# A change to a kernel

A Trainium2 kernel in raw Bass. Each change is traced through the code before it is run; then its result is given, and at the end why.

## The inputs

From the reference program:

~~~python
D_MODEL = 1024
BATCH = 1
SEQ = 2048
DEPTH = 1
DEC_BATCH = 8
DEC_SEQ = 8
PAST_LEN = 4096
PAGE_SIZE = 128
HEAD_DIM = 64
N_HEADS = D_MODEL // HEAD_DIM
SWA_HEADS = N_HEADS // 2
GDN_HEADS = N_HEADS - SWA_HEADS
SWA_KV_HEADS = 2
GQA_GROUP = SWA_HEADS // SWA_KV_HEADS
WINDOW = 128
ATTN_SCALE = HEAD_DIM ** -0.5
GDN_DK = HEAD_DIM
GDN_DV = HEAD_DIM
CONV_W = 4
GDN_CHUNK = 64
N_GROUPS = 8
EXPERTS_PER_GROUP = 8
N_EXPERTS = N_GROUPS * EXPERTS_PER_GROUP
TOP_K_IN_GROUP = 2
D_EXPERT = D_MODEL // 4
MOE_BLOCK = 128
EPS = 1e-6
SWA_Q = SWA_HEADS * HEAD_DIM
SWA_KV = SWA_KV_HEADS * HEAD_DIM
GDN_QK = GDN_HEADS * GDN_DK
GDN_V = GDN_HEADS * GDN_DV
GDN_CONV_CH = 2 * GDN_QK + GDN_V
D_MIX = SWA_Q + GDN_V
IN_SPLITS = (SWA_Q,
             SWA_Q + SWA_KV,
             SWA_Q + 2 * SWA_KV,
             SWA_Q + 2 * SWA_KV + GDN_CONV_CH,
             SWA_Q + 2 * SWA_KV + GDN_CONV_CH + GDN_V,
             SWA_Q + 2 * SWA_KV + GDN_CONV_CH + GDN_V + GDN_HEADS)
~~~

The reference program's inputs, by name, type and shape:

~~~text
x_prompt: float32 [1, 2048, 1024]
x_sample: float32 [8, 8, 1024]
cache_swa_k: float32 [1, 8, 128, 2, 64]
cache_swa_v: float32 [1, 8, 128, 2, 64]
state_gdn_conv: float32 [1, 8, 3, 1536]
state_gdn: float32 [1, 8, 8, 64, 64]
norm_mix: float32 [1, 1024]
w_in: float32 [1, 1024, 2832]
swa_sinks: float32 [1, 8]
gdn_conv_w: float32 [1, 4, 1536]
gdn_A_log: float32 [1, 8]
gdn_dt_bias: float32 [1, 8]
gdn_norm_w: float32 [1, 64]
w_out: float32 [1, 1024, 1024]
norm_ffn: float32 [1, 1024]
w_router_group: float32 [1, 1024, 8]
b_router_group: float32 [1, 8]
w_router_expert: float32 [1, 1024, 64]
b_router_expert: float32 [1, 8, 8]
w_exp_gate: float32 [1, 64, 1024, 256]
w_exp_up: float32 [1, 64, 1024, 256]
w_exp_down: float32 [1, 64, 256, 1024]
norm_final: float32 [1024]
~~~

## The kernel

This version passes the check below. Parts that the changes do not touch are left out, as marked.

~~~python
import math
from contextlib import ExitStack
import numpy as np
import concourse.bass as bass
from concourse import mybir
F32 = mybir.dt.float32
I32 = mybir.dt.int32
U32 = mybir.dt.uint32
ALU = mybir.AluOpType
ACT = mybir.ActivationFunctionType
AX = mybir.AxisListType.X
P = 128
D = 1024
SEQ = 2048
NT = SEQ // P
ABSENT = 1 << 20
DB, DT = 8, 8
# ... lines 18 to 20 left out
H = 8
HD = 64
KVH = 2
W = 128
CW = 4
CC = 3 * H * HD
QKV = H * HD + 2 * KVH * HD
ZAB = H * HD + 2 * H
DIN = QKV + CC + ZAB
KC = D // P
NG, EPG = 8, 8
NE = NG * EPG
NR = NG + NE
DE = D // 4
# ... lines 35 to 40 left out
PLACES = TILES
# ... lines 42 to 46 left out
def constants():
# ... lines 48 to 71 left out
    row = np.arange(P)
    seq = 2 * np.arange(DB // 2)[None, :] + row[:, None] // HD
    key, tok = np.arange(W + NS), row % DT
    at = key[None, None, :] - W
# ... lines 76 to 85 left out
    room = PLACES * P * np.arange(NE)
# ... lines 87 to 99 left out
ROUTE_MIX = ROUTE["live"].stop
# ... lines 101 to 103 left out
        self.eng, self.sem, self.base, self.n = eng, sem, 0, 0
# ... lines 105 to 114 left out
    def sb(self, name, shape, dt=F32):
        return self.enter_context(self.nc.sbuf_tensor(self.prefix + name, shape, dt))
# ... lines 117 to 145 left out
def rows(ap, i, n=P):
    return ap[bass.ds(i * P, n), :]
class Count:
    def __init__(self, sem, n=1, short=None):
        self.sem, self.n = sem, n
        self.short = n if short is None else short
    def after(self, eng, t, k=None):
        if t >= 0:
            here = self.short if t == SAMPLES else self.n
            lost = self.n - self.short if t > SAMPLES else 0
            eng.wait_ge(self.sem, self.n * t - lost + (here if k is None else min(k, here)))
def project_in(nc, A, S, room_out):
# ... lines 158 to 177 stand in the diff
        return NJ * s + sum(1 for i in range(min(n, NJ)) if job_at(s, i)[0])
    xs = A["x_sample"].rearrange("b t d -> (b t) d")
    xp = A["x_prompt"][0]
    w_in = A["w_in"][0].rearrange("(c p) n -> p c n", p=P)
    with Phase(nc, "p1_") as ctx:
        sb, sem = ctx.sb, ctx.sem
        on = Once(ctx)
        two = range(2)
        def count(name, n=1):
            return Count(sem(name), n)
# ... lines 188 to 190 left out
        heads, rscale = sb("heads", [P, 2, 32]), sb("rscale", [P, 1])
# ... lines 192 to 204 left out
        s_ext = room_x[:, 3 * D - 12 * DB * (DT + CW - 1):].rearrange("p (c b t) -> p c b t", c=12, b=DB)
# ... lines 206 to 209 left out
        ss, ms, rstd = ([sb(f"{n}{b}", [P, 1]) for b in two] for n in ("ss", "ms", "rstd"))
        xt = [sb("xt0", [P, KC, SN]), room_out[:, KC * H * HD:].rearrange("p (c n) -> p c n", c=KC)]
# ... lines 212 to 219 stand in the diff
        win = [sb(f"win{b}", [P, SN]) for b in two]
        zst, vst = [sb(f"zst{b}", [P, H * HD]) for b in two], [sb(f"vst{b}", [P, KVH * HD]) for b in two]
        us = sb("us", [P, 3, H * HD])
        kvst = [us[:, b, :] for b in range(3)]
        last_k = win[1]
        kp, last3 = sb("kp", [P, KVH * HD]), sb("last3", [(CW - 1) * CC // P, P])
# ... lines 226 to 236 stand in the diff
        turned, xt_vec, xt_act = count("turned", 2), count("xt_vec"), count("xt_act")
        acc_done = count("acc_done")
        freed_act, freed_vec = count("freed_act"), count("freed_vec")
        tail_kept = count("tail_kept")
# ... lines 241 to 252 stand in the diff
                  (WV, WAB, "qkv", WC)]
        MOVES = sum(max(lo, 512 * g) < min(hi, 512 * (g + 1)) for g in range(6) for lo, hi, _, _ in PIECES)
# ... lines 255 to 257 left out
        def columns(lo, hi):
            if WZ <= lo and hi <= WV:
                return w_gate[:, :, lo - WZ:hi - WZ]
            assert hi <= WZ or lo >= WV
            return w[:, :, lo:hi] if hi <= WZ else w[:, :, lo - H * HD:hi - H * HD]
        def freed(eng, n):
            if n >= 0:
                before = sum(ON_ACT[i] for i in range(n + 1))
                if ON_ACT[n]:
                    eng.wait_ge(freed_act.sem, before)
# ... lines 268 to 274 stand in the diff
                if t >= 4:
                    turned.after(sp, t - 4 if t < 6 else t - 2)
                sp.dma_start(x_at(t)[0:n_rows(t)], rows(xp, t) if t < NT else xs).then_inc(
# ... lines 278 to 285 left out
            at, wd = LOADS[0]
            sp.dma_start(columns(at, at + wd), w_in[:, :, SOURCE[at]:SOURCE[at] + wd]).then_inc(w_loaded[at], 16)
            sp.dma_start(taps_in, A["gdn_conv_w"][0].rearrange("k (c p) -> (k c) p", p=P)).then_inc(on["w_conv_in"], 16)
            sp.dma_start(rscale[:], A["c_rscale"]).then_inc(on["later_in"], 16)
            sp.dma_start(heads[:].rearrange("p u h -> p (u h)"), A["c_heads"]).then_inc(on["later_in"], 16)
            sp.dma_start(y[:, 0:2, :].rearrange("p c (b j) -> p (c b) j", b=4), A["cache_swa_k"][0].rearrange("b j h d -> j b (h d)")
# ... lines 292 to 302 stand in the diff
            sp.dma_start(conv_s[:, 0:CW - 1, :], A["state_gdn_conv"][0]).then_inc(on["misc_out"], 16)
            sp.wait_ge(on["cache_turned"], 2)
            sp.dma_start(S["kct"], y[:, 2:4, :].rearrange("p c n -> p (c n)")).then_inc(on["cache_out"], 16)
            sp.wait_ge(on["zeroed"], 1)
            for n in two:
                sp.dma_start(S["ak"][n][:, 0:W], zero[:]).then_inc(on["misc_out"], 16)
            sp.dma_start(S["av"][0:W, :], zero[:]).then_inc(on["misc_out"], 16)
            ids = S["ids"].rearrange("r c -> (r c)").rearrange("(p n) -> p n", p=P)
            for n in range(9):
                sp.dma_start(ids[:, 121 * n:121 * (n + 1)], zero[:, 0:121]).then_inc(on["misc_out"], 16)
# ... lines 313 to 328 left out
            def store_mixed():
# ... lines 330 to 337 left out
                for u in two:
                    sp.dma_start(S["kv"][SEQ:NTOK, 512 * u:512 * (u + 1)], s_kv[u * NS:(u + 1) * NS]).then_inc(on["s_out"], 16)
            def root_chain(s, step):
                if step == 0:
                    sums_kept.after(sp, s)
                    for g in range(4):
                        sp.dma_start(S["sums"][s, g], sums[32 * g:32 * g + 4]).then_inc(on["sums_out"], 16)
                elif step == 1:
                    sp.wait_ge(on["sums_out"], 64 * (s + 1))
                    sp.dma_start(roots[:], S["sums"][s].rearrange("g h (b n) -> (g h b) n", b=8)
                                 ).then_inc(on["roots_in"], 16)
                elif step == 2:
# ... lines 350 to 368 stand in the diff
                    if s == ST - 1 and n == 1:
# ... lines 370 to 391 stand in the diff
                        freed(sp, index(s, n))
                        if m < 4:
                            sp.dma_start(S["aq"][:, m, cols], win[b][:]).then_inc(win_out[b], 16)
                        else:
                            at = slice(W + s * SN, W + (s + 1) * SN)
# ... lines 397 to 399 left out
                    if kind == "gate":
                        t = 4 * s + k
                        freed(sp, index(s, n))
                        sp.dma_start(rows(S["z"], t), zst[t % 2][:]).then_inc(z_out[t % 2], 16)
                    if kind == "values":
# ... lines 405 to 425 stand in the diff
            sp.wait_ge(on["cache_out"], 16)
            sp.wait_ge(on["s_out"], 16 * 6)
            sp.wait_ge(kq_out, 16 * 8 * ST)
            for b in two:
                sp.wait_ge(win_out[b], 16 * sum(3 if m == 4 else 1 for s in range(ST) for m in range(5)
                                                if win_users(s, m) % 2 == b))
                sp.wait_ge(z_out[b], 16 * (NT - len(LATER)) // 2)
                sp.wait_ge(v_out[b], 16 * NT // 2)
            for b in range(3):
                sp.wait_ge(kv_out[b], 16 * len(range(b, 8 * ST, 3)))
# ... lines 436 to 473 left out
        def _(act):
# ... lines 475 to 488 left out
            def fill(s, i, c, job):
# ... lines 490 to 495 left out
                nc.scalar.copy(ext[q % 3][:, 0:CW - 1], tails[:, c, :]).then_inc(on["tail_taken"], 1)
                acc_done.after(act, job)
                nc.scalar.copy(ext[q % 3][:, CW - 1:], ps[:, job % 4, :]).then_inc(freed_act.sem, 1)
                act.wait_ge(on["tail_taken"], q + 1)
                freed(act, job)
                nc.scalar.copy(tails[:, c, :], ext[q % 3][:, SN:]).then_inc(tail_kept.sem, 1)
            def tanh(q, c):
                summed_taps.after(act, q)
                silu_done.after(act, q - 2)
                nc.scalar.activation(th[q % 2][:], y[:, c, :], ACT.Tanh, scale=0.5).then_inc(tanh_done.sem, 1)
# ... lines 506 to 512 stand in the diff
                act.wait_ge(v_out[b], 16 * (t // 2))
                nc.scalar.copy(vst[b][:], ps[:, job % 4, 0:KVH * HD])
                nc.scalar.copy(ab[:, t, :], ps[:, job % 4, KVH * HD:KVH * HD + 2 * H]).then_inc(freed_act.sem, 1)
            def back(s, k):
                at = 8 * s + k
                back_turned.after(act, at)
                act.wait_ge(kv_out[at % 3], 16 * (at // 3))
                if s == ST - 1:
                    act.wait_ge(on["us_out"], 16 * MOVES)
                    act.wait_ge(on["ab_in"], 16)
                nc.scalar.mul(kvst[at % 3], ps[:, BACK_BANK[k % 3], :], 0.5).then_inc(back_act.sem, 1)
            def turned_sample(step):
                act.wait_ge(on["s_turns"], step + 1)
                eight = ps[:, 7, :].rearrange("p (c b t) -> p c b t", b=DB, t=DT)
                if step == 0:
# ... lines 528 to 531 left out
                    nc.scalar.copy(s_ak, ps[:, 7, 7 * NS:]).then_inc(on["s_turned"], 1)
# ... lines 533 to 546 left out
            def sample_sums():
                act.wait_ge(on["s_sums"], 1)
                nc.scalar.copy(s_root, ps[0:NS, 7, 0:2 * H]).then_inc(on["s_sums_kept"], 1)
            def sample_back():
                act.wait_ge(on["s_backs"], 1)
                nc.scalar.copy(s_kv[0:NS], ps[0:NS, 7, :]).then_inc(on["s_back_kept"], 1)
# ... lines 553 to 557 left out
            for s in range(ST):
                for n in range(NJ + 1):
                    job = index(s, n)
                    kind, k = job_at(s, n)
                    before, kb = JOBS[n - 1] if n else ("", 0)
                    if n in SQUARE_AT and 4 * s + 4 + SQUARE_AT[n] < TILES:
                        square(4 * s + 4 + SQUARE_AT[n])
                    if n in TURN_AT and 4 * s + 4 + TURN_AT[n] < TILES:
                        evacuate_x(4 * s + 4 + TURN_AT[n])
                    if s == ST - 1 and n in TURNED_AT:
# ... lines 568 to 575 stand in the diff
                        sample_back()
                    if s == ST - 1 and n in SAMPLE_AT and SAMPLE_AT[n] < 2:
                        g = SAMPLE_AT[n]
                        act.wait_ge(on["sampled"], g + 1)
                        for b in range(3):
                            act.wait_ge(kv_out[b], 16 * len(range(b, 8 * s, 3)))
                        if g == 0:
# ... lines 583 to 585 left out
                            nc.scalar.copy(us[NS:P, 0, :], ps[NS:P, 7, :]).then_inc(on["us_ready"], 1)
                        else:
                            nc.scalar.copy(us[:, 1, :], ps[:, 7, :]).then_inc(on["us_ready"], 1)
                    if kind == "conv":
                        fill(s, n, k, job)
                    if s == 0 and n == 1:
                        act.wait_ge(on["cache_turns"], 2)
                        nc.scalar.copy(y[:, 3, :], ps[:, 7, :]).then_inc(on["cache_turned"], 1)
                    if before == "conv":
# ... lines 595 to 616 stand in the diff
            def norm(t):
                b, r = t % 2, n_rows(t)
# ... lines 619 to 625 left out
            def convolve(s, i, c, job):
# ... lines 627 to 634 left out
                for k in range(1, CW):
                    taps_own.after(dve, q, k)
                    ins = stt(y[:, c, :], src[:, k:k + SN], w_conv[:, c, k:k + 1], y[:, c, :], ALU.mult, ALU.add)
                    ins.then_inc(summed_taps.sem if k == CW - 1 else taps_own.sem, 1)
            def silu(q, c):
                tanh_done.after(dve, q)
                stt(y[:, c, :], th[q % 2][:], 1.0, y[:, c, :], ALU.add, ALU.mult).then_inc(silu_done.sem, 1)
            def window(s, m, job):
                b = win_users(s, m) % 2
# ... lines 644 to 658 stand in the diff
                back_turned.after(dve, at)
                dve.wait_ge(kv_out[at % 3], 16 * (at // 3))
                nc.vector.tensor_copy(kvst[at % 3], ps[:, BACK_BANK[k % 3], :]).then_inc(back_vec.sem, 1)
# ... lines 662 to 668 stand in the diff
                nc.vector.tensor_scalar_mul(xg[:, :, H:], ab[:, :, H:], -1.0).then_inc(on["xg_ready"], 1)
                dve.wait_ge(on["xg_ready"], 2)
                stt(eg, xg, -1.0, xg, ALU.mult, ALU.max).then_inc(on["abs_ready"], 1)
            def gate_rates():
                dve.wait_ge(on["log_ready"], 1)
                stt(eg, xg, 0.0, eg, ALU.max, ALU.add).then_inc(on["soft_ready"], 1)
                dve.wait_ge(on["soft_ready"], 1)
                dve.wait_ge(on["rate_ready"], 1)
                stt(gb[:, :, 0:H], eg[:, :, 0:H], -1.0, bc(log_rate[:], [P, TILES, H], 1), ALU.mult, ALU.mult
                    ).then_inc(on["gb_ready"], 1)
                nc.vector.tensor_scalar_mul(gb[:, :, 2 * H:], eg[:, :, H:], -1.0).then_inc(on["gb_ready"], 1)
# ... lines 680 to 697 left out
            def sample_wide():
                dve.wait_ge(on["s_rooted"], 1)
# ... lines 700 to 707 stand in the diff
            norm(0)
            for t in range(4):
# ... lines 710 to 716 left out
            for s in range(ST):
                for n in range(NJ + 1):
                    job = index(s, n)
                    kind, k = job_at(s, n)
                    before, kb = JOBS[n - 1] if n else ("", 0)
                    if n in NORM_AT and 4 * s + 4 + NORM_AT[n] < TILES:
                        norm(4 * s + 4 + NORM_AT[n])
                    if n in TURN_AT and 4 * s + 4 + TURN_AT[n] < TILES:
# ... lines 725 to 735 stand in the diff
                        for b in range(3):
                            dve.wait_ge(kv_out[b], 16 * len(range(b, 8 * s, 3)))
                        nc.vector.tensor_copy(us[0:NS, 2, :], ps[0:NS, 7, :]).then_inc(on["us_ready"], 1)
                        wd = DIN - 5 * 512
                        nc.vector.tensor_copy(us[NS:P, 2, 0:wd], ps[NS:P, 7, 0:wd]).then_inc(on["us_ready"], 1)
                    if s == 0 and n == 4:
                        dve.wait_ge(on["cache_out"], 16)
                    if kind == "conv":
                        convolve(s, n, k, job)
                    if s == 0 and n == 1:
                        dve.wait_ge(on["cache_turns"], 1)
# ... lines 747 to 770 stand in the diff
            def turn(t):
                r = n_rows(t)
                normed.after(pe, t)
                if t >= 8 and t % 4 == 0:
                    back_vec.after(pe, t - 5)
# ... lines 776 to 781 left out
            def channels(s, at, job, first):
                if first:
                    pe.wait_ge(w_loaded[max(a for a, wd in LOADS if a <= at)], 16)
# ... lines 785 to 789 left out
            def tokens(s, j, at, wd, job, first):
                if first:
                    pe.wait_ge(w_loaded[at], 32 if at == WV else 16)
                freed(pe, job - 4)
                for c in range(KC):
                    ins = mm(ps[:, job % 4, 0:wd], xt[s % 2][:, c, j * P:(j + 1) * P], columns(at, at + wd)[:, c],
                             start=(c == 0), stop=(c == KC - 1))
                ins.then_inc(acc_done.sem, 1)
            def add_squares(s, u):
                sq_done.after(pe, 8 * s + 7 - 4 * u)
# ... lines 800 to 806 stand in the diff
                if k < 4:
                    silu_done.after(pe, 12 * s + 11)
                else:
                    scaled.after(pe, 2 * s)
                if k == 0:
                    back_vec.after(pe, 4 * s - 1)
                elif k < 3:
                    (xt_vec if k == 1 else xt_act).after(pe, min(4 * s + 7, TILES - 1))
                elif k < 7:
                    back_act.after(pe, 4 * s + k - 3)
                else:
                    back_vec.after(pe, 4 * s + k - 7)
                if s == ST - 1:
                    pe.wait_ge(on["s_back_kept"], 2)
                j = k % 4
                for c in range(4):
                    ins = tr(ps[:, BACK_BANK[k % 3], c * P:(c + 1) * P], y[:, (8 if k < 4 else 4) + c, j * P:(j + 1) * P], ident[:])
                ins.then_inc(back_turned.sem, 1)
# ... lines 825 to 886 left out
            tr(ps[:, 6, 0:CW * CC // P], taps_in, ident[0:CW * CC // P, 0:CW * CC // P]).then_inc(on["taps_turned"], 1)
            for s in range(ST):
                xt_vec.after(pe, 4 * s + 3)
                xt_act.after(pe, 4 * s + 3)
                for n in range(NJ + 1):
                    job = index(s, n)
                    if n in TURN_AT and 4 * s + 4 + TURN_AT[n] < TILES:
                        turn(4 * s + 4 + TURN_AT[n])
                    if n in SUMS_AT:
                        add_squares(s, SUMS_AT[n])
                    if s == ST - 1 and n in SAMPLE_AT:
                        sample(SAMPLE_AT[n])
                    if s == ST - 1 and n in TURNED_AT:
# ... lines 900 to 913 stand in the diff
                        tr(ps[0:(CW - 1) * CC // P, 6, P:2 * P], tails[:].rearrange("p c t -> p (c t)"), ident[:]
                           ).then_inc(on["kp_turned"], 1)
# ... lines 916 to 924 left out
                    kind, k = job_at(s, n)
                    if kind:
# ... lines 927 to 930 left out
                        else:
                            at, wd = (WZ, H * HD) if kind == "gate" else (WV, KVH * HD + 2 * H)
                            tokens(s, k, at, wd, job, s == 0)
class Signal:
    def __init__(self, sem, n, ahead=1):
        self.sem, self.n, self.ahead = sem, n, ahead
    def back(self, i, d):
        return self.n * (i + (1 + self.ahead - d))
# ... lines 939 to 957 left out
        self.sums, self.tops = sums[:, 0:n], cut(tops, 0, (n, NG + 1))
# ... lines 959 to 964 left out
        self.both = cut(both, 0, (n + 1, NE))
        self.bias, self.route = bias, route
# ... lines 967 to 1030 left out
    both = c.both.rearrange("p t e -> p (t e)")
    mm(out[:, 0:(n + 1) * NE], upto[:], both, start=True, stop=False)
    for d in range(1, n + 1):
        ins = mm(out[:, d * NE:(n + 1) * NE], ones[:], both[:, 0:(n + 1 - d) * NE], start=False, stop=(d == n))
    return ins
def mix_prompt(nc, A, S, O, K):
    GH, KV = H * HD, KVH * HD
    NL = len(STEPS)
    NQ, SI = NT + 1, SAMPLES
    with Phase(nc, "p3_") as ctx:
        sb, sem = ctx.sb, ctx.sem
        on = Once(ctx)
        two = range(2)
        def count(name, n=1, short=None):
            return Count(sem(name), n, short)
# ... lines 1046 to 1053 left out
        upto, after, ones = (sb(n, [P, P]) for n in ("upto", "after", "ones"))
# ... lines 1055 to 1063 left out
        kv = [sb(f"kv{b}", [P, 2, H, HD]) for b in two]
# ... lines 1065 to 1068 left out
        th = sb("th", [P, H, HD])
# ... lines 1070 to 1105 left out
        bias, route = keys_flat[:, 6 * NE:6 * NE + NR], keys_flat[:, 6 * NE + NR:6 * NE + NR + ROUTE_MIX]
# ... lines 1107 to 1118 left out
        ps = ctx.psum([P, 8, 512], "ps")
# ... lines 1120 to 1167 left out
        for name, cache, at in (("k", A["cache_swa_k"], GH), ("v", A["cache_swa_v"], GH + KV)):
# ... lines 1169 to 1397 left out
        def _(act):
            def four(bank):
                return ps[:, bank, :].rearrange("p (h t) -> p h t", h=4)
            def pair_decays(t):
                if t == SI:
# ... lines 1403 to 1405 left out
                    src, bias = ps[:, 2:4, :].rearrange("p a (h t) -> p (a h) t", h=4), gates[:, NT, 2 * H:]
                else:
                    limited.after(act, t)
                    src, bias = dec, g_bias[:, data(t), :]
# ... lines 1410 to 1572 left out
            for t in range(NQ):
                front, back, far = t + 1 < NQ, t > 0, t > 1
# ... lines 1575 to 1610 left out
        def _(dve):
# ... lines 1612 to 1666 left out
            def sample_terms():
                b = SI % 2
                scale = bc(es[0:NS, 0:H], [NS, H, HD], 2)
# ... lines 1670 to 1687 left out
            def state_terms(t):
# ... lines 1689 to 1692 left out
                scale = bc(e_up[:, data(t), :].rearrange("p (m a) -> p a m", a=2), [P, 2, 4, HD], 3)
# ... lines 1694 to 1787 left out
            def window_output(t):
                pv_done.after(dve, t)
                proj_done.after(dve, t - 2)
                if t == SI:
                    heads = ps[:, 7, 0:4 * NS].rearrange("p (b j a t) -> p a j b t", b=DB, j=2, a=2)
# ... lines 1793 to 1847 left out
            sums = ps[:, 6, 0:NT * H].rearrange("p (t h) -> p t h", t=NT)
# ... lines 1849 to 1864 left out
            for g in two:
                heads = slice(4 * g, 4 * g + 4)
# ... lines 1867 to 1869 left out
            for t in range(NQ):
                front, back, far = t + 1 < NQ, t > 0, t > 1
# ... lines 1872 to 1953 left out
        def _(pe):
            mm, tr = nc.tensor.matmul, nc.tensor.transpose
            def pair_sums(t):
# ... lines 1957 to 1966 left out
                for k in range(4):
                    for n in two:
                        row = n * HD + 4 * data(t) + k
# ... lines 1970 to 2100 left out
            def scores(t, g):
# ... lines 2102 to 2109 left out
                if t == SI:
                    flat = aq[b][:].rearrange("p m t -> p (m t)")
                    for d in range(4 * g, 4 * g + 4):
                        for v in two:
                            row, at = 64 * (d % 2) + 32 * v, d // 2 % 2 * (W + NS)
# ... lines 2115 to 2262 left out
            for t in range(NQ):
                front, back, far = t + 1 < NQ, t > 0, t > 1
# ... lines 2265 to 2353 left out
def moe(nc, A, S, O, K):
# ... lines 2355 to 2359 left out
    wg, wu, wd = A["w_exp_gate"][0], A["w_exp_up"][0], A["w_exp_down"][0]
    yp = O["y_prompt"][0]
    ys = O["y_sample"].rearrange("b t d -> (b t) d")
    with Phase(nc, "p5_") as ctx:
        sb, sem = ctx.sb, ctx.sem
        on = Once(ctx)
# ... lines 2366 to 2371 left out
        two = range(2)
# ... lines 2373 to 2390 left out
        th = [cut(y_arena, b * DE, (DE,)) for b in two]
# ... lines 2392 to 2403 left out
        bias = work[:, 8 * D:8 * D + NR]
# ... lines 2405 to 2434 left out
        ps = ctx.psum([P, 8, 512])
        gate_in, up_in, down_in = ([sem(f"{n}{b}_in") for b in ring] for n in ("gate", "up", "down"))
# ... lines 2437 to 2528 left out
        def _(pool):
# ... lines 2530 to 2542 left out
            def gather_listed(j, b, arrived):
# ... lines 2544 to 2547 left out
                def step(k):
# ... lines 2549 to 2604 left out
            def step(i, b):
# ... lines 2606 to 2631 left out
        def _(act):
            act.wait_ge(on["shifted"], 1)
            nc.scalar.activation(last.ex, last.ex, ACT.Exp).then_inc(on["exps"], 1)
            def gate(j, b):
                act.wait_ge(gu_done.sem, gu_done.all(j))
                act.wait_ge(mid_ready.sem, mid_ready.back(j, 2))
                nc.scalar.activation(th[b], ps[:, 2 + b, 0:DE], ACT.Tanh, scale=0.5).then_inc(th_ready.sem, 1)
# ... lines 2639 to 2683 left out
        def _(dve):
# ... lines 2685 to 2736 left out
            step, k = 1, 0
            while step < NE:
                own(nc.vector.tensor_copy(cum[1 - k][:, 0:step], cum[k][:, 0:step]))
                own(tt(cum[1 - k][:, step:], cum[k][:, step:], cum[k][:, 0:NE - step], ALU.add))
                step, k = 2 * step, 1 - k
# ... lines 2742 to 2758 left out
            def gate(j, b):
                dve.wait_ge(th_ready.sem, th_ready.all(j))
                dve.wait_ge(midt_ready.sem, midt_ready.back(j, 2))
                nc.vector.scalar_tensor_tensor(mid[b], th[b], 1.0, ps[:, 2 + b, 0:DE], ALU.add, ALU.mult
                                               ).then_inc(mid_own.sem, 1)
                dve.wait_ge(mid_own.sem, mid_own.all(j))
                nc.vector.scalar_tensor_tensor(mid[b], mid[b], 0.5, ps[:, 2 + b, DE:], ALU.mult, ALU.mult
                                               ).then_inc(mid_ready.sem, 1)
# ... lines 2767 to 2805 left out
            def scale(t):
                c, o, r = t % len(kept), t % OB, n_rows(t)
                dve.wait_ge(on["rs_ready"], t + 1)
                nc.vector.scalar_tensor_tensor(out[o][0:r], out[o][0:r], rs[c][0:r], gain[0:r], ALU.mult, ALU.mult
                                               ).then_inc(on["out_ready"], 1)
# ... lines 2811 to 2904 left out
def build(nc, A, O):
    S = scratch(nc)
    with Phase(nc, "k_") as keep:
        room = keep.sb("room", [P, KC * D])
        project_in(nc, A, S, room)
        K = {"room": room, "ident": keep.sb("ident", [P, P])}
# ... lines 2911 to 2925 left out
def kernel(**inputs):
# ... lines 2927 to 2934 left out
    for name, a in named.items():
        arrays[f"in_{name}"] = a
        A[name] = nc.dram_tensor(f"in_{name}", a.shape, mybir.dt.from_np(a.dtype), kind="ExternalInput").ap()
# ... lines 2938 to 2942 left out
~~~

## The check

Each version is built for the chip and then run in the instruction-level simulator with its race detector on. The run must end, and the outputs must be finite and agree with the reference within bounds. A version can fail by a data race, a semaphore race, a deadlock, NaN or inf, wrong values, a read of memory that it has not written, or a refusal by the build. The simulator fills memory that was never written with NaN and refuses most reads of bytes that still belong to an earlier tile.

## Change 1, to the kernel above

~~~diff
--- before.py
+++ after.py
@@ -158,20 +158,27 @@
     WK, WC, WZ, WV = H * HD, H * HD + KVH * HD, H * HD + KVH * HD + CC, 2 * H * HD + KVH * HD + CC
     WAB = WV + KVH * HD
     ST, SN = 4, SEQ // 4
-    JOBS = [("conv", c) for c in (4, 5, 6, 7, 0, 1, 2, 3, 8, 9, 10, 11)] + [("window", m) for m in range(5)]
-    JOBS += [("values", 0), ("gate", 0), ("values", 1), ("values", 2), ("gate", 1), ("values", 3), ("gate", 2), ("gate", 3)]
+    WINDOWS = (4, 0, 1, 2, 3)
+    JOBS = [("conv", c) for c in (4, 5, 6, 7, 0, 1, 2, 3, 8, 9, 10, 11)] + [("values", k) for k in range(4)]
+    JOBS += [("window", m) for m in WINDOWS] + [("gate", k) for k in range(4)]
     NJ = len(JOBS)
     TURN_AT, SQUARE_AT, NORM_AT = {2: 0, 4: 1, 6: 2, 8: 3}, {0: 0, 2: 1, 4: 2, 6: 3}, {1: 0, 3: 1, 5: 2, 7: 3}
     SQUARES = {2: (0,), 3: (1,), 4: (2,), 5: (3,), 8: (4, 5), 9: (6, 7)}
-    SUMS_AT, KEEP_AT, KEYS_AT, QUERIES_AT, BACK_AT = {7: 1, 11: 0}, 12, 18, 20, 17
-    ROOTS = {13: 0, 14: 1, 15: 2, 16: 3, 19: 4}
+    SUMS_AT, KEEP_AT, SCALE_AT = {7: 1, 11: 0}, 11, 17
+    STORE_AT = {18: (0, 1), 19: (2, 3)}
+    ROOTS = {11: (0,), 12: (1,), 16: (2, 3)}
+    BACKS = {17 + k: (k,) for k in range(8)}
+    LAST_BACKS = {17 + k: (2 * k, 2 * k + 1) for k in range(4)}
     SAMPLE_AT, LAST_AT = {3: 0, 4: 1, 5: 2}, 18
-    TURNED_AT, CONV_AT, SAMPLE_SUMS_AT, WIDE_AT, SAMPLE_BACK_AT = {6: 0, 7: 1, 8: 2}, 9, 13, 14, 17
-    LAST_VALUES = JOBS.index(("values", 3))
+    TURNED_AT, CONV_AT, SAMPLE_SUMS_AT, WIDE_AT, SAMPLE_BACK_AT = {6: 0, 7: 1, 8: 2}, 9, 11, 12, 16
+    SPREAD_AT, SAMPLE_SCALE_AT, MIXED_AT = 15, 14, 17
+    LAST_VALUES, FIRST_WINDOW = JOBS.index(("values", 3)), JOBS.index(("window", WINDOWS[0]))
     BACK_BANK = [7, 4, 5]
     LATER = [("gate", k) for k in range(4)]
     def job_at(s, n):
         return JOBS[n] if n < NJ and not (s == ST - 1 and JOBS[n] in LATER) else ("", 0)
+    def backs_at(s, n):
+        return (LAST_BACKS if s == ST - 1 else BACKS).get(n, ())
     ORDER = [job_at(s, n)[0] for s in range(ST) for n in range(NJ) if job_at(s, n)[0]]
     ON_ACT = [k in ("conv", "values") for k in ORDER]
     def index(s, n):
@@ -212,8 +219,9 @@
         ext = [sb(f"ext{b}", [P, CW - 1 + SN]) for b in range(3)]
         tails = sb("tails", [P, CC // P, CW - 1])
         y = sb("y", [P, CC // P, SN])
-        th = [sb(f"th{b}", [P, SN]) for b in two]
-        yy = [sb(f"yy{b}", [P, SN]) for b in range(4)]
+        room = sb("th", [P, 2 * SN])
+        th = [room[:, b * SN:(b + 1) * SN] for b in two]
+        yy = sb("yy", [P, 4, SN])
         sums = sb("sums", [P, SN])
         roots = sb("roots", [P, SN // 8])
         spread = sb("spread", [P, 4, SN])
@@ -226,11 +234,10 @@
         ab = sb("ab", [P, TILES, 2 * H])
         log_rate, shift = sb("log_rate", [P, H]), sb("shift", [P, H])
         TH = TILES * H
-        room = spread[:].rearrange("p a n -> p (a n)")
         xg, eg, gb = (room[:, at:at + k * TH].rearrange("p (t h) -> p t h", t=TILES)
                       for at, k in ((0, 2), (2 * TH, 2), (4 * TH, 3)))
         zero = sb("zero", [P, P])
-        taps_in = th[0][0:CW * CC // P, 0:P]
+        taps_in = room[0:CW * CC // P, 0:P]
         ps = ctx.psum([P, 8, 512])
         x_in = [sem(f"x{b}_in") for b in two]
         squared, rooted, normed = count("squared"), count("rooted"), count("normed")
@@ -241,12 +248,12 @@
         summed_taps, tanh_done, silu_done, sq_done = (count(n) for n in ("summed_taps", "tanh_done", "silu_done", "sq_done"))
         taps_own = count("taps_own", 3)
         sums_done, sums_kept, scaled = count("sums_done"), count("sums_kept"), count("scaled", 4)
-        spread_in = count("spread_in", 32)
+        keys_spread, queries_spread = count("keys_spread", 32), count("queries_spread", 32)
         back_turned, back_act, back_vec = count("back_turned"), count("back_act"), count("back_vec")
         win_out, z_out, v_out = ([sem(f"{n}{b}_out") for b in two] for n in ("win", "z", "v"))
         kv_out = [sem(f"kv{b}_out") for b in range(3)]
         kq_out = sem("kq_out")
-        LOADS = [(WC + 512, 512), (WC, 512), (WC + 1024, 512), (0, 640), (WZ, 512), (WV, 144)]
+        LOADS = [(WC + 512, 512), (WC, 512), (WC + 1024, 512), (WV, 144), (0, 640), (WZ, 512)]
         SOURCE = {0: 0, WC: QKV, WC + 512: QKV + 512, WC + 1024: QKV + 1024, WZ: QKV + CC}
         w_loaded = {at: sem(f"w{at}_in") for at, _ in LOADS}
         PIECES = [(0, H * HD, "qkv", 0), (WK, WC, "qkv", WK), (WC, WZ, "conv", 0), (WZ, WV, "z", 0),
@@ -268,7 +275,7 @@
                 else:
                     eng.wait_ge(freed_vec.sem, n + 1 - before)
         def win_users(s, m):
-            return 5 * s + m
+            return 5 * s + WINDOWS.index(m)
         @block.sync
         def _(sp):
             def load_x(t):
@@ -292,11 +299,13 @@
                          ).then_inc(on["cache_in"], 16)
             load_x(4)
             load_x(5)
-            for at, wd in LOADS[1:5]:
-                sp.dma_start(columns(at, at + wd), w_in[:, :, SOURCE[at]:SOURCE[at] + wd]).then_inc(w_loaded[at], 16)
-            sp.dma_start(columns(WV, WAB), w_in[:, :, QKV - KVH * HD:QKV]).then_inc(w_loaded[WV], 16)
-            with nc.allow_non_contiguous_dma(reason="16 gate columns of each row"):
-                sp.dma_start(columns(WAB, DIN), w_in[:, :, DIN - 2 * H:]).then_inc(w_loaded[WV], 16)
+            for at, wd in LOADS[1:]:
+                if at == WV:
+                    sp.dma_start(columns(WV, WAB), w_in[:, :, QKV - KVH * HD:QKV]).then_inc(w_loaded[WV], 16)
+                    with nc.allow_non_contiguous_dma(reason="16 gate columns of each row"):
+                        sp.dma_start(columns(WAB, DIN), w_in[:, :, DIN - 2 * H:]).then_inc(w_loaded[WV], 16)
+                else:
+                    sp.dma_start(columns(at, at + wd), w_in[:, :, SOURCE[at]:SOURCE[at] + wd]).then_inc(w_loaded[at], 16)
             sp.dma_start(log_rate[:], A["gdn_A_log"].to_broadcast([P, H])).then_inc(on["gates_in"], 16)
             sp.dma_start(shift[:], A["gdn_dt_bias"].to_broadcast([P, H])).then_inc(on["gates_in"], 16)
             conv_s = S["conv_s"].rearrange("(b t) n -> b t n", b=DB)
@@ -350,19 +359,17 @@
                     sp.wait_ge(on["root_own"], 3 * s + 3)
                     sp.dma_start(S["roots"][s].rearrange("g h (b n) -> (g h b) n", b=8), roots[:]
                                  ).then_inc(on["roots_out"], 16)
-                elif step == 3:
+                else:
                     sp.wait_ge(on["roots_out"], 16 * (s + 1))
                     scaled.after(sp, 2 * s - 1)
-                    spread_roots(s, 1)
-                else:
-                    scaled.after(sp, 2 * s)
-                    spread_roots(s, 0)
-            def spread_roots(s, u):
+                    spread_roots(s, 1, spread, keys_spread)
+                    spread_roots(s, 0, yy, queries_spread)
+            def spread_roots(s, u, to, landed):
                 for a in two:
                     h = 2 * u + a
-                    sp.dma_start(spread[a * HD:(a + 1) * HD],
+                    sp.dma_start(to[a * HD:(a + 1) * HD],
                                  S["roots"][s, :, h:h + 1, :].rearrange("g o n -> o g n").to_broadcast([HD, 4, SN])
-                                 ).then_inc(spread_in.sem, 16)
+                                 ).then_inc(landed.sem, 16)
             for s in range(ST):
                 cols = slice(s * SN, (s + 1) * SN)
                 for n in range(NJ + 1):
@@ -370,22 +377,34 @@
                         load_rows()
                     if s == ST - 1 and n == 10:
                         store_samples()
-                    if s == ST - 1 and n == BACK_AT + 5:
+                    if s == ST - 1 and n == MIXED_AT:
                         store_mixed()
                     if n in TURN_AT:
                         t = 4 * (s + 1) + TURN_AT[n] + 2
                         if t < TILES:
                             load_x(t)
-                    if n in ROOTS:
-                        root_chain(s, ROOTS[n])
-                    if KEYS_AT < n <= KEYS_AT + 4:
-                        c = n - KEYS_AT - 1
+                    for step in ROOTS.get(n, ()):
+                        root_chain(s, step)
+                    for c in STORE_AT.get(n, ()):
                         scaled.after(sp, 2 * s, c + 1)
                         sp.dma_start(S["kq"][:, c, 0, cols], y[:, 4 + c, :]).then_inc(kq_out, 16)
-                    if QUERIES_AT < n <= QUERIES_AT + 4:
-                        c = n - QUERIES_AT - 1
+                    for c in STORE_AT.get(n, ()):
                         scaled.after(sp, 2 * s + 1, c + 1)
                         sp.dma_start(S["kq"][:, c, 1, cols], y[:, c, :]).then_inc(kq_out, 16)
+                    if s == ST - 1 and n == LAST_AT + 1:
+                        sp.wait_ge(on["gb_ready"], 3)
+                        sp.dma_start(S["gb"].rearrange("(n p) c -> p n c", p=P), gb).then_inc(on["gb_out"], 16)
+                        sp.wait_ge(on["kp_ready"], 1)
+                        sp.dma_start(S["kp"], kp[:]).then_inc(on["misc_out"], 16)
+                        sp.dma_start(S["last3"], last3[:]).then_inc(on["misc_out"], 16)
+                    for k in backs_at(s, n):
+                        at, tile = 8 * s + k, 4 * s + k % 4
+                        col = slice(H * HD, 2 * H * HD) if k < 4 else slice(0, H * HD)
+                        if k < 4:
+                            back_act.after(sp, 4 * s + k)
+                        else:
+                            back_vec.after(sp, 4 * s + k - 4)
+                        sp.dma_start(rows(S["kv"], tile)[:, col], kvst[at % 3]).then_inc(kv_out[at % 3], 16)
                     kind, k = job_at(s, n)
                     if kind == "window":
                         m, b = k, win_users(s, k) % 2
@@ -405,21 +424,6 @@
                         t = 4 * s + k
                         freed(sp, index(s, n))
                         sp.dma_start(S["av"][W + t * P:W + (t + 1) * P, :], vst[t % 2][:]).then_inc(v_out[t % 2], 16)
-                    if s == ST - 1 and n == LAST_VALUES + 2:
-                        sp.wait_ge(on["gb_ready"], 3)
-                        sp.dma_start(S["gb"].rearrange("(n p) c -> p n c", p=P), gb).then_inc(on["gb_out"], 16)
-                    if n > BACK_AT:
-                        k = n - BACK_AT - 1
-                        at, tile = 8 * s + k, 4 * s + k % 4
-                        col = slice(H * HD, 2 * H * HD) if k < 4 else slice(0, H * HD)
-                        if k < 4:
-                            back_act.after(sp, 4 * s + k)
-                        else:
-                            back_vec.after(sp, 4 * s + k - 4)
-                        sp.dma_start(rows(S["kv"], tile)[:, col], kvst[at % 3]).then_inc(kv_out[at % 3], 16)
-            sp.wait_ge(on["kp_ready"], 1)
-            sp.dma_start(S["kp"], kp[:]).then_inc(on["misc_out"], 16)
-            sp.dma_start(S["last3"], last3[:]).then_inc(on["misc_out"], 16)
             sp.wait_ge(on["gb_out"], 16)
             sp.wait_ge(on["us_out"], 16 * MOVES)
             sp.wait_ge(on["misc_out"], 16 * 15)
@@ -506,7 +510,8 @@
             def square_y(s, i, c):
                 silu_done.after(act, 12 * s + i)
                 sums_done.after(act, 2 * s + i // 4 - 1)
-                nc.scalar.activation(yy[i % 4][:], y[:, c, :], ACT.Square).then_inc(sq_done.sem, 1)
+                scaled.after(act, 2 * s - 1)
+                nc.scalar.activation(yy[:, i % 4, :], y[:, c, :], ACT.Square).then_inc(sq_done.sem, 1)
             def values(t, job):
                 b = t % 2
                 acc_done.after(act, job)
@@ -568,8 +573,11 @@
                         turned_sample(TURNED_AT[n])
                     if s == ST - 1 and n == CONV_AT + 1:
                         sample_tanh()
-                    if s == ST - 1 and n == CONV_AT + 3:
                         sample_squares()
+                    if n == KEEP_AT:
+                        sums_done.after(act, 2 * s + 1)
+                        act.wait_ge(on["sums_out"], 64 * s)
+                        nc.scalar.copy(sums[:], ps[:, 6, :]).then_inc(sums_kept.sem, 1)
                     if s == ST - 1 and n == SAMPLE_SUMS_AT:
                         sample_sums()
                     if s == ST - 1 and n == SAMPLE_BACK_AT:
@@ -595,22 +603,21 @@
                         tanh(12 * s + n - 1, kb)
                     for i in SQUARES.get(n, ()):
                         square_y(s, i, JOBS[i][1])
-                    if n == KEEP_AT:
-                        sums_done.after(act, 2 * s + 1)
-                        act.wait_ge(on["sums_out"], 64 * s)
-                        nc.scalar.copy(sums[:], ps[:, 6, :]).then_inc(sums_kept.sem, 1)
                     if kind == "values":
                         values(4 * s + k, job)
-                    if BACK_AT < n <= BACK_AT + 4:
-                        back(s, n - BACK_AT - 1)
-            act.wait_ge(on["gates_in"], 32)
-            nc.scalar.activation(log_rate[:], log_rate[:], ACT.Exp).then_inc(on["rate_ready"], 1)
-            act.wait_ge(on["abs_ready"], 1)
-            nc.scalar.activation(eg, eg, ACT.Exp, scale=-1.0).then_inc(on["exps_ready"], 1)
-            act.wait_ge(on["exps_ready"], 1)
-            nc.scalar.activation(eg, eg, ACT.Ln, bias=1.0).then_inc(on["log_ready"], 1)
-            act.wait_ge(on["soft_ready"], 1)
-            nc.scalar.activation(gb[:, :, H:2 * H], eg[:, :, H:], ACT.Exp, scale=-1.0).then_inc(on["gb_ready"], 1)
+                    for b in backs_at(s, n):
+                        if b < 4:
+                            back(s, b)
+                    if s == ST - 1 and n == FIRST_WINDOW + 1:
+                        act.wait_ge(on["gates_in"], 32)
+                        nc.scalar.activation(log_rate[:], log_rate[:], ACT.Exp).then_inc(on["rate_ready"], 1)
+                        act.wait_ge(on["abs_ready"], 1)
+                        nc.scalar.activation(eg, eg, ACT.Exp, scale=-1.0).then_inc(on["exps_ready"], 1)
+                        act.wait_ge(on["exps_ready"], 1)
+                        nc.scalar.activation(eg, eg, ACT.Ln, bias=1.0).then_inc(on["log_ready"], 1)
+                    if s == ST - 1 and n == FIRST_WINDOW + 2:
+                        act.wait_ge(on["soft_ready"], 1)
+                        nc.scalar.activation(gb[:, :, H:2 * H], eg[:, :, H:], ACT.Exp, scale=-1.0).then_inc(on["gb_ready"], 1)
         @block.vector
         def _(dve):
             stt = nc.vector.scalar_tensor_tensor
@@ -644,15 +651,17 @@
                 acc_done.after(dve, job)
                 before = [(r, k) for r in range(ST) for k in range(5) if win_users(r, k) < win_users(s, m)]
                 dve.wait_ge(win_out[b], 16 * sum(3 if k == 4 else 1 for r, k in before if win_users(r, k) % 2 == b))
+                if win_users(s, m) == win_users(ST - 1, 4) + 2:
+                    dve.wait_ge(on["kp_turned"], 1)
                 nc.vector.tensor_copy(win[b][:], ps[:, job % 4, :]).then_inc(freed_vec.sem, 1)
             def gate(t, job):
                 acc_done.after(dve, job)
                 dve.wait_ge(z_out[t % 2], 16 * (t // 2))
                 nc.vector.tensor_copy(zst[t % 2][:], ps[:, job % 4, :]).then_inc(freed_vec.sem, 1)
             def scale(s, u):
-                spread_in.after(dve, 2 * s + 1 - u)
+                (keys_spread if u else queries_spread).after(dve, s)
                 for c in range(4):
-                    nc.vector.tensor_tensor(y[:, 4 * u + c, :], y[:, 4 * u + c, :], spread[:, c, :], ALU.mult
+                    nc.vector.tensor_tensor(y[:, 4 * u + c, :], y[:, 4 * u + c, :], (spread if u else yy)[:, c, :], ALU.mult
                                             ).then_inc(scaled.sem, 1)
             def back(s, k):
                 at = 8 * s + k
@@ -662,7 +671,7 @@
             def gate_terms():
                 dve.wait_ge(on["gates_in"], 32)
                 freed(dve, index(ST - 1, LAST_VALUES))
-                scaled.after(dve, 2 * ST - 1)
+                silu_done.after(dve, 12 * ST - 1)
                 dve.wait_ge(on["ab_in"], 16)
                 nc.vector.tensor_tensor(xg[:, :, 0:H], ab[:, :, 0:H], bc(shift[:], [P, TILES, H], 1), ALU.add
                                         ).then_inc(on["xg_ready"], 1)
@@ -700,8 +709,8 @@
                 for u in (1, 0):
                     nc.vector.tensor_copy(s_wide[u], bc(s_root[:, u * H:(u + 1) * H], [NS, H, HD], 2)).then_inc(on["s_widened"], 1)
             def sample_scale():
+                dve.wait_ge(on["s_spread"], 2)
                 for u in (1, 0):
-                    dve.wait_ge(on["s_spread"], 2 - u)
                     four = s_y[:, 4 * u:4 * u + 4, :].rearrange("p c t -> p (c t)")
                     nc.vector.tensor_tensor(four, four, ps[:, 7, 256 * u:256 * u + 256], ALU.mult).then_inc(on["s_scaled"], 1)
             dve.wait_ge(on["consts_in"], 48)
@@ -725,11 +734,11 @@
                         evacuate_x(4 * s + 4 + TURN_AT[n])
                     if s == ST - 1 and n == CONV_AT:
                         sample_conv()
-                    if s == ST - 1 and n == CONV_AT + 2:
+                    if s == ST - 1 and n == CONV_AT + 1:
                         sample_silu()
                     if s == ST - 1 and n == WIDE_AT:
                         sample_wide()
-                    if s == ST - 1 and n == WIDE_AT + 2:
+                    if s == ST - 1 and n == SAMPLE_SCALE_AT:
                         sample_scale()
                     if s == ST - 1 and SAMPLE_AT.get(n) == 2:
                         dve.wait_ge(on["sampled"], 3)
@@ -747,24 +756,24 @@
                         nc.vector.tensor_copy(y[:, 2, :], ps[:, 6, :]).then_inc(on["cache_turned"], 1)
                     if before == "conv":
                         silu(12 * s + n - 1, kb)
-                    if kind == "window":
-                        window(s, k, job)
-                    if s == ST - 1 and n == LAST_VALUES + 1:
-                        gate_terms()
-                    if s == ST - 1 and n == LAST_VALUES + 2:
-                        gate_rates()
-                    if kind == "gate":
-                        gate(4 * s + k, job)
-                    if n == KEYS_AT:
-                        scale(s, 1)
-                    if n == QUERIES_AT:
-                        scale(s, 0)
                     if s == ST - 1 and n == LAST_AT:
                         dve.wait_ge(on["kp_turned"], 1)
                         nc.vector.tensor_copy(kp[:], ps[:, 6, 0:P])
                         nc.vector.tensor_copy(last3[:], ps[0:(CW - 1) * CC // P, 6, P:2 * P]).then_inc(on["kp_ready"], 1)
-                    if n > BACK_AT + 4:
-                        back(s, n - BACK_AT - 1)
+                    for b in backs_at(s, n):
+                        if b >= 4:
+                            back(s, b)
+                    if kind == "window":
+                        window(s, k, job)
+                    if s == ST - 1 and n == FIRST_WINDOW:
+                        gate_terms()
+                    if s == ST - 1 and n == FIRST_WINDOW + 1:
+                        gate_rates()
+                    if kind == "gate":
+                        gate(4 * s + k, job)
+                    if n == SCALE_AT:
+                        scale(s, 1)
+                        scale(s, 0)
         @block.tensor
         def _(pe):
             mm, tr = nc.tensor.matmul, nc.tensor.transpose
@@ -800,7 +809,7 @@
                 if u:
                     sums_kept.after(pe, s - 1)
                 for g in range(4):
-                    ins = mm(ps[32 * g:32 * g + 32, 6, :], heads[:, u, :], yy[g][:], start=(u == 1), stop=(u == 0))
+                    ins = mm(ps[32 * g:32 * g + 32, 6, :], heads[:, u, :], yy[:, g, :], start=(u == 1), stop=(u == 0))
                 ins.then_inc(sums_done.sem, 1)
             def back(s, k):
                 at = 8 * s + k
@@ -900,14 +909,14 @@
                         turn_sample(TURNED_AT[n])
                     if s == ST - 1 and n == SAMPLE_SUMS_AT:
                         sample_sums()
-                    if s == ST - 1 and n == WIDE_AT + 1:
+                    if s == ST - 1 and n == SPREAD_AT:
                         spread_sample_roots()
                     if s == ST - 1 and n == SAMPLE_BACK_AT:
                         turn_sample_back()
-                    if n > BACK_AT:
-                        back(s, n - BACK_AT - 1)
+                    for b in backs_at(s, n):
+                        back(s, b)
                     if s == ST - 1 and n == LAST_AT:
-                        freed(pe, index(s, 16))
+                        freed(pe, index(s, FIRST_WINDOW))
                         tail_kept.after(pe, 12 * ST - 1)
                         sums_kept.after(pe, s)
                         tr(ps[:, 6, 0:P], last_k[:, SN - P:SN], ident[:])
~~~

### Trace

1. The hunks, in order.
- `JOBS`: conv n=0..11, values 12..15, windows (4,0,1,2,3) at 16..20, gates 21..24. NJ=25, `LAST_VALUES`=15, `FIRST_WINDOW`=16. New step tables.
- `th` is cut from a new `room` [P,1024]; `yy` becomes one [P,4,512] tensor.
- `xg`, `eg`, `gb`, `taps_in` lie in `room`.
- `spread_in` splits into `keys_spread`, `queries_spread`.
- `LOADS`: WV ahead of 0 and WZ; `win_users` follows `WINDOWS`.
- SP: both spreads at step 3, the query roots into `yy`; stores of `kq`, `gb`, `kp`, `last3`, `kv` and `store_mixed` move.
- ACT: `square_y` waits on `scaled`; `sums` copy at n=11; sample steps earlier; gate activations at n=17, 18.
- DVE: `window` waits on `kp_turned`; `scale` reads `spread` or `yy`; `gate_terms` waits on `silu_done`; `sample_scale` waits `s_spread` ≥ 2 once, at n=14.
- PE: `yy[:, g, :]`, `spread_sample_roots` at n=15, backs by `backs_at`, `freed` index 16.

2. Space and shapes. TILES = NT+1 = 17, so TH = 136 and `gb` ends at 4·136+3·136 = 952 ≤ 1024 columns of `room`. `th` and `yy` keep their byte totals. All new operands are fp32 SBUF read by ACT, DVE, PE or DMA, which is legal.

3. `room` reuse. `xg` covers columns 0..271, `eg` 272..543, `gb` 544..951, over both `th` halves. Can `gate_terms` write while `th` is in use? `silu_done.after(dve, 47)` waits for 48, the last read of `th`, and each silu followed its tanh. If `sample_tanh` uses `th`, its lines are left out. For the prompt path the hazard ends at that wait.

4. `yy` as spread target. SP step 3 at n=16 writes `yy`. Its last reader is `add_squares(s, 0)` at n=11, which raises `sums_done` to 2s+2. ACT's copy waits for that and raises `sums_kept`; SP step 0 waits `sums_kept.after(sp, s)` before steps 1 to 3. In the next trip `square_y` waits `scaled.after(act, 2s-1)`: for s=1, 4·1+4 = 8, both scales of s=0. For s=0 no wait is emitted and none is needed. `queries_spread.after(dve, s)` waits 32s+32, two DMAs of 16 a trip on a semaphore of its own. Both directions are ordered.

5. The `sums` copy at n=11 on ACT. It now precedes `fill` of job 11 and waits on PE's `add_squares(s,0)` at n=11, which needs `sq_done` ≥ 8s+8. The squares 6, 7 were issued at ACT n=9, after silu 7 at DVE n=8. PE then runs job 11 and ACT fills it. No cycle forms here.

6. Sample chain, s=3, by position in each queue.
- ACT n=10: `sample_tanh`, then `sample_squares`. DVE n=10: `sample_silu` comes before `convolve` of job 10 and needs only the sample tanh.
- PE n=11: `sample_sums`; ACT n=11 copies after `s_sums` ≥ 1.
- DVE n=12: `sample_wide` waits `s_rooted`.
- DVE n=14: `sample_scale` starts with `dve.wait_ge(on["s_spread"], 2)`.
- PE n=15: `spread_sample_roots`. Its body is left out; by its old place (n=15, with `sample_scale` at n=16 reading bank 7) it is the producer of `s_spread`.

The consumer step is now numbered below the producer step. Does PE need anything from DVE at n ≥ 14 before it reaches n=15?

7. PE jobs 11..14 of s=3. `index(3, n)` = 75+n. In `tokens`, `freed(pe, job - 4)`: job 87 (n=12) waits on job 83 (n=8, conv, ON_ACT), job 88 on 84, job 89 on 85 (n=10). All are freed by ACT's `fill`. `fill` for conv 10 needs `ext[q % 3]` free, at most DVE's convolve of n=7 (the lines are left out), well before DVE n=14. `TURN_AT` ends at 8 and backs start at 17. `spread_sample_roots` at n=15 needs `s_widened` from DVE n=12, which precedes `sample_scale`. `s_rooted` is raised in lines left out, from `s_sums_kept` of ACT n=11. PE reaches n=15 without DVE n=14, so DVE stalls and resumes; the inversion is no deadlock.

8. Bank 7 in that chain. PE writes the two halves for u = 1 and 0. The single wait for 2 keeps DVE's reads behind both writes, as the Trainium skill's page "PSUM — Partial Sum Buffer" demands per bank and quadrant. `turn_sample_back` at PE n=16 follows, ACT `sample_back` at n=16 raises `s_back_kept`, and PE `back` at n=17 has `pe.wait_ge(on["s_back_kept"], 2)` before it writes bank 7. ACT's n=16 needs only PE n=16, which needs `s_scaled` from DVE n=14.

9. Scale and backs, s<3. DVE n=17: `window(m=0)`, then both scales. SP n=16 runs steps 2 and 3 before the store of window 4, so the spreads are issued without DVE n≥16. PE: k=0 at n=17 through k=7 at n=24; k=4 at n=21 waits `scaled` ≥ 8s+4, met at DVE n=17. DVE backs k=4..7 at n=21..24 precede the gates; PE's `back(k=7)` waits `back_vec` ≥ 4s+1 from DVE n=21. `kv_out` stores go in k order on SP. The overwrite of `y` in the next trip is guarded in `convolve` lines left out; SP issues the `kq` stores at n=18, 19, earlier than before.

10. Backs, s=3, at = 24..31. PE n=17: k=0,1; n=18: k=2,3, then the `kp` transposes; n=19: k=4,5; n=20: k=6,7. k=3 waits `back_act` ≥ 13 (ACT k=0, n=17). ACT n=17 runs back 0, 1 and then waits `abs_ready` from `gate_terms` at DVE n=16, which needs values job 90 freed at ACT n=15. DVE n=17 `gate_rates` waits `log_ready` from ACT n=17; ACT's backs there need `us_out`, `ab_in` and `kv_out` of earlier at, none behind DVE n=17. k=4 waits `back_act` ≥ 14, k=6 ≥ 16. ACT k=3 (at=27, slot 0) waits `kv_out[0]` ≥ 144: nine stores at 0..24, the last issued at SP n=17. DVE k=4 (at=28, slot 1) waits 144, store at=25, also SP n=17. DVE k=6 (at=30) needs store 27 at SP n=18, after `scaled` ≥ 30 from DVE n=17. SP n=19 waits `gb_ready` 3 (DVE n=17 twice, ACT n=18) and `kp_ready` (DVE n=18). Every wait points backwards.

11. `last_k = win[1]`. `win_users(3,4)` = 15, so b=1, as `last_k` requires. `freed(pe, 91)` is the copy of that window. The next writer of `win[1]` is user 17 (m=1, n=18), and `win_users(ST-1,4)+2` = 17 waits `kp_turned` ≥ 1. That increment rides on the second transpose; the Trainium skill's page "TensorE: Matmul & The Clock Gate" states that matmuls end in program order, so the read of `last_k` is complete. The `win_out` totals use `win_users` on both sides. Bank 6 is free by `sums_kept.after(pe, s)`.

12. Weights. Values at n=12 wait `w_loaded[WV]` ≥ 32: two DMAs, still issued once each. `channels` picks by `max(a ... if a <= at)`, independent of list order. `misc_out` keeps its count, since `kp` and `last3` are stored once each.

13. Weighing. The printed lines show no cycle and no unordered access. The riskiest new accesses are the DMA into `yy`, closed by `sums_kept.after(sp, s)` and `scaled.after(act, 2 * s - 1)`, and the overwrite of `win[1]`, closed by `dve.wait_ge(on["kp_turned"], 1)`. The remaining risk lies in the sample helpers that are left out: their buffers at the earlier steps and their waits, where a race or a deadlock remains possible. The forecast is a pass.

Verdict before the run: it passes the check (chance of passing: 57 in 100).

### Result

The version passed the check. It also gave the right result on a Trainium2 chip.

## Why change 1 passed

A near version failed with a data race:

~~~text
PsumBankConflict: PSUM bank conflict (core 0): DVE READ(p1_ps) and the earlier PE WRITE(p1_ps) both use PSUM bank 7, partitions 0-31, and nothing orders them: the earlier instruction is PE instruction #1096 and engine DVE is only synchronized with PE instructions through #1092.
Prior Instruction I-3691 :  PE Matmult out=[dt.float32@p1_ps_set+3776:[[4096, 128], [1, 64]]] in=[dt.float32@p1_ident_set:[[128, 64], [1, 64]], dt.float32@p1_x_set+2432:[[3072, 64], [1, 128]]] start_tensor_calc=True stop_tensor_calc=True tile_size=(64, 128) tile_position=(0, 0)  update:S[p1_s_spread]++1
[cut]
~~~

From that version to this one:

~~~diff
--- before.py
+++ after.py
@@ -710,6 +710,6 @@
                     nc.vector.tensor_copy(s_wide[u], bc(s_root[:, u * H:(u + 1) * H], [NS, H, HD], 2)).then_inc(on["s_widened"], 1)
             def sample_scale():
+                dve.wait_ge(on["s_spread"], 2)
                 for u in (1, 0):
-                    dve.wait_ge(on["s_spread"], 2 - u)
                     four = s_y[:, 4 * u:4 * u + 4, :].rearrange("p c t -> p (c t)")
                     nc.vector.tensor_tensor(four, four, ps[:, 7, 256 * u:256 * u + 256], ALU.mult).then_inc(on["s_scaled"], 1)
~~~

The most fragile place is PSUM bank 7 in the sample chain of the last trip. `sample_scale` moved on DVE from `WIDE_AT + 2` (n=16) to `SAMPLE_SCALE_AT` = 14, while `spread_sample_roots` stays at n=15 on PE. DVE now waits at that point for PE and reads as soon as `s_spread` allows.

The line that holds it is `dve.wait_ge(on["s_spread"], 2)` ahead of the loop: both increments arrive before either half of `ps[:, 7, ...]` is read.

The near version kept `dve.wait_ge(on["s_spread"], 2 - u)`. For u=1 that waits for 1 only, and reads columns 256..511. The message shows the gap: DVE was synchronized with PE through #1092, while #1096 also writes bank 7. Its printed output offset 3776 = 7·512 + 192 gives columns 192..255, the other half, with `s_spread`++1. The wait for 1 did not cover that matmul, so its increment is the second.

The rule comes from the message and from the Trainium skill's page "PSUM — Partial Sum Buffer": two engines collide on one bank and quadrant even at disjoint columns, so the guard goes by bank, not by address.

The same `2 - u` line stands in the passing kernel. There DVE first ran `window` at n=15, whose `acc_done.after(dve, job)` covers PE's n=15 job, issued after `spread_sample_roots`. The near version on a chip: not run.

The trace in hindsight. Step 8 decided it, with "The single wait for 2 keeps DVE's reads behind both writes"; step 7 ruled out a deadlock from the inverted step numbers.

Step 10's "after `scaled` ≥ 30" holds: store 27 is issued at SP n=18 behind the four `kq` stores of that step, and the last of them follows `scaled.after(sp, 7, 2)`, which waits for 4·7+2 = 30.

Steps 3, 6, 7, 8 and 9 rested on left-out lines: the buffer of `sample_tanh`, the producers of `s_spread` and `s_rooted`, the waits of `turn_sample_back`, the `ext` and `y` guards. Step 13 did not rank bank 7 among the riskiest accesses. The result settles the doubt over the sample helpers for this run.

To carry over. When a PSUM reader is moved earlier in its engine's queue, recheck whether its own wait covers every matmul into that bank and quadrant, not only the columns it reads. A partial count may have been safe only through another wait that used to precede it.
